# A change to a kernel

A Trainium2 kernel in raw Bass. Each change is traced through the code before it is run; then its result is given, and at the end why.

## The inputs

From the reference program:

~~~python
D_MODEL = 1024
BATCH = 1
SEQ = 1024
DEPTH = 1
CHUNK = 64
N_META = 16
D_CONV = D_MODEL
CONV_W = 3
N_FOX_HEADS = 16
FOX_HEAD_DIM = 64
D_ATT = N_FOX_HEADS * FOX_HEAD_DIM
N_GROUPS = 4
EXPERTS_PER_GROUP = 8
N_EXPERTS = N_GROUPS * EXPERTS_PER_GROUP
TOP_K_IN_GROUP = 2
D_EXPERT = 512
Q_BLOCK = 128
MOE_BLOCK = 128
EPS = 1e-6
SPLIT_SIZES = (D_CONV, D_CONV, D_CONV, D_ATT, D_ATT, D_ATT, N_FOX_HEADS, D_MODEL, D_MODEL)
IN_COLS = sum(SPLIT_SIZES)
kernel_name = "hybrid_conv_fox_hiermoe_block"
_drawn_inputs = setup_inputs
def setup_inputs(seed: int = 0) -> dict:
    key = jax.random.key(seed)
    ks = jax.random.split(key, 24)
    nrm = lambda k, shape, s: jax.random.normal(k, shape, jnp.float32) * s
    Dm = D_MODEL
    return {
        "x": nrm(ks[0], (BATCH, SEQ, Dm), 1.0),
        "meta_tokens": nrm(ks[1], (N_META, Dm), 1.0),
        "norm1_g": 1.0 + nrm(ks[2], (DEPTH, Dm), 0.02),
        "w_in": nrm(ks[3], (DEPTH, Dm, IN_COLS), Dm ** -0.5),
        "b_forget": jax.random.uniform(ks[4], (DEPTH, N_FOX_HEADS), jnp.float32, 1.0, 4.0),
        "conv_w": nrm(ks[5], (DEPTH, CONV_W, D_CONV), CONV_W ** -0.5),
        "w_conv_out": nrm(ks[6], (DEPTH, D_CONV, Dm), D_CONV ** -0.5),
        "q_norm_g": 1.0 + nrm(ks[7], (DEPTH, FOX_HEAD_DIM), 0.02),
        "k_norm_g": 1.0 + nrm(ks[8], (DEPTH, FOX_HEAD_DIM), 0.02),
        "w_att_out": nrm(ks[9], (DEPTH, D_ATT, Dm), D_ATT ** -0.5),
        "w_merge_out": nrm(ks[10], (DEPTH, Dm, Dm), Dm ** -0.5),
        "norm2_g": 1.0 + nrm(ks[11], (DEPTH, Dm), 0.02),
        "w_router_group": nrm(ks[12], (DEPTH, Dm, N_GROUPS), Dm ** -0.5),
        "b_router_group": nrm(ks[13], (DEPTH, N_GROUPS), 0.01),
        "w_router_expert": nrm(ks[14], (DEPTH, Dm, N_EXPERTS), Dm ** -0.5),
        "b_router_expert": nrm(ks[15], (DEPTH, N_EXPERTS), 0.01),
        "w_exp_gate": nrm(ks[16], (DEPTH, N_EXPERTS, Dm, D_EXPERT), Dm ** -0.5),
        "w_exp_up": nrm(ks[17], (DEPTH, N_EXPERTS, Dm, D_EXPERT), Dm ** -0.5),
        "w_exp_down": nrm(ks[18], (DEPTH, N_EXPERTS, D_EXPERT, Dm), D_EXPERT ** -0.5),
    }
def setup_inputs(seed=0):
    import zlib
    import numpy as np
    out = dict(_drawn_inputs(seed))
    spreads = {}
    factors = {'q_norm_g': 5.332, 'k_norm_g': 6.167, 'b_router_group': 5.889, 'b_router_expert': 4.175}
    for name, (base, spread) in spreads.items():
        noise = np.random.default_rng([zlib.crc32(name.encode()), seed]).standard_normal(out[name].shape)
        drawn = base * np.exp(spread * noise) if base else spread * noise
        out[name] = __import__('jax').numpy.asarray(drawn.astype(out[name].dtype))
    for name, factor in factors.items():
        out[name] = (out[name] * factor).astype(out[name].dtype)
    return out
~~~

## The kernel

This version passes the check below. Parts that the changes do not touch are left out, as marked.

~~~python
from contextlib import ExitStack
import concourse.bass as bass
from concourse import mybir
F32 = mybir.dt.float32
F32R = mybir.dt.float32r
BF16 = mybir.dt.bfloat16
I32 = mybir.dt.int32
ALU = mybir.AluOpType
ACT = mybir.ActivationFunctionType
AX = mybir.AxisListType
P = 128
BANK = 512
D = 1024
KT = D // P
SEQ = 1024
NB = SEQ // P
META = 16
L = SEQ + META
H, HD = 16, 64
NG, EPG = 4, 8
NE = NG * EPG
DE = 512
KE = DE // P
EPS = 1e-6
SLOTS = 2 * SEQ
XROWS = SLOTS + P
MAXBLK = SLOTS // P + NE - 1
NEG = -float(2 ** 100)
MROW = 96
COL = dict(B=0, C=D, U=2 * D, Q=3 * D, K=4 * D, V=5 * D, F=6 * D, GA=6 * D + H, GB=7 * D + H)
class Memory:
    def __init__(self, nc):
        self.nc = nc
        self.base = (nc.sbuf_base + 63) // 64 * 64
        self.size = nc.sbuf_top - self.base
    def at(self, name, offset, shape, dtype=F32):
        n = 4
        for s in shape[1:]:
            n *= s
        if dtype == BF16:
            n //= 2
        assert offset + n <= self.size, (name, offset + n, self.size)
        return self.nc.alloc_sbuf_tensor_at(name, shape, dtype, offset=self.base + offset)
def f32(ap):
    return ap.bitcast(F32)
def gate(eng, sem, value, passed):
    eng.wait_ge(sem, value)
    eng.sem_inc(passed, 1)
# ... lines 49 to 52 left out
def norm1(nc, mem, sem, ctx, io, hT):
    h_hi, h_lo = hT
    base = 66560
# ... lines 56 to 64 left out
    g_in, consts = sem("n1_g_in"), sem("n1_consts")
# ... lines 66 to 68 left out
    def rows(n):
# ... lines 70 to 72 left out
    with nc.Block() as block:
        @block.sync
        def _(sp):
            sp.dma_start(g_b[:], io["norm1_g"].partition_broadcast(P)).then_inc(g_in, 16)
            def load(n, s):
                r = rows(n)
                sp.wait_ge(xn_done, n + 1)
                src = io["meta_tokens"] if r == META else x_blocks[bass.ds(n, 1)].rearrange("a p d -> p (a d)")
                sp.dma_start(x_sb[s][0:r, :], src).then_inc(x_in[s], 16)
# ... lines 82 to 97 left out
        def _(act):
            def front(n, s):
# ... lines 100 to 105 left out
                act.activation(stat[0:r, 2 + s:3 + s], stat[0:r, s:s + 1], ACT.Sqrt,
                               scale=1.0 / D, bias=epsc[0:r, :]).then_inc(rms, 1)
# ... lines 108 to 155 left out
        def _(pe):
            pe.sem_inc(turned, 2)
            pe.wait_ge(consts, 3)
# ... lines 159 to 166 left out
            with pe.Fori(0, 3) as i:
                turn(2 * i + 1, 1)
# ... lines 169 to 174 stand in the diff
        self.raw = [mem.at(f"{name}_raw{i}", base + 4096 * i, [P, KT, P]) for i in range(slots)]
        base += 4096 * slots
        self.hi = [mem.at(f"{name}_whi{i}", base + 4096 * i, [P, KT, P], F32R) for i in range(slots)]
        base += 4096 * slots
        self.lo = [mem.at(f"{name}_wlo{i}", base + 4096 * i, [P, KT, P], F32R) for i in range(slots)]
        self.raw_in = [sem(f"{name}_raw_in{i}") for i in range(slots)]
        self.hi_done, self.lo_done, self.used, self.passed = (
            sem(f"{name}_{s}") for s in ("whi", "wlo", "wused", "passed"))
    def load(self, sp, source, n, s):
        gate(sp, self.lo_done, n + 1, self.passed)
        sp.dma_start(self.raw[s][:], source.rearrange("(k p) c -> p k c", p=P)).then_inc(self.raw_in[s], 16)
    def split_hi(self, act, n, s, use):
        act.wait_ge(self.raw_in[s], 16 * use + 16)
        act.wait_ge(self.used, n + 1)
        act.activation(self.hi[s][:], self.raw[s][:], ACT.Copy).then_inc(self.hi_done, 1)
# ... lines 190 to 195 left out
        last = None
# ... lines 197 to 202 left out
def conv_merge(nc, mem, sem, ctx, io, hT, cT):
    h_hi, h_lo = hT
    conv_hi_sb, conv_lo_sb = cT
    base = 132096
# ... lines 207 to 214 left out
    sga, part, sgb = c_sb, y0, y1
# ... lines 216 to 221 left out
    ones = io["onesp"]
# ... lines 223 to 230 left out
    sgb_done, part_done, part_stored, sgb_stored, passed, part_free, sgb_free = (
        sem("cm_" + s) for s in ("sgb", "part", "part_stored", "sgb_stored", "pool_passed", "part_free", "sgb_free"))
    w_in, w_conv = io["w_in"][0], io["w_conv_out"][0]
    with nc.Block() as block:
# ... lines 235 to 271 left out
        def _(act):
# ... lines 273 to 283 left out
            with act.Fori(0, KT) as m:
# ... lines 285 to 291 left out
                act.activation(y0[:], z[:, 0:SEQ], ACT.Copy,
                               scale=cw[:, bass.ds(m, 1), 0]).then_inc(y0_done, 1)
# ... lines 294 to 311 left out
        def _(dve):
# ... lines 313 to 366 left out
            def gated(m, more):
# ... lines 368 to 375 left out
                dve.sem_inc(evac[1], 1)
# ... lines 377 to 382 left out
        def _(pe):
            pe.sem_inc(forget.used, 1)
            pe.sem_inc(ring.used, 3)
# ... lines 386 to 396 left out
            with pe.Fori(0, KT) as m:
                pe.wait_ge(evac[0], m + 9)
                ring.product(pe, 3 * m + 24, 0, hT, out_of[0], halves)
                pe.wait_ge(evac[1], m + 9)
                ring.product(pe, 3 * m + 25, 1, cT, out_of[1], halves)
# ... lines 402 to 408 stand in the diff
    base = 66560
    raw = [mem.at(f"qk_raw{i}", base + 8192 * i, [P, KT // 2, BANK]) for i in range(2)]
# ... lines 411 to 424 left out
    mm = [ctx.enter_context(nc.psum_tensor(f"qk_mm{i}", [P, BANK], F32)) for i in range(3)]
    pT = [ctx.enter_context(nc.psum_tensor(f"qk_T{i}", [P, CT, P], F32)) for i in range(3)]
    raw_in = [sem(f"qk_raw_in{i}") for i in range(2)]
    names = ("whi", "wlo", "w_used", "sp_passed", "pool_passed", "mm_done", "sq_done", "summed", "rms_done",
             "rstd_done", "freed", "turned", "t_hi_done", "evac", "gains_in", "gains", "stored", "v_done", "pe_passed")
# ... lines 430 to 436 stand in the diff
        return META if t == NB else P
    def toks(t):
        return slice(t * P, t * P + rows(t))
    def turned_cols(tile, c, t, gcol):
        first = t * P if gcol == 2 else META + t * P if t < NB else 0
        return tile[:, bass.ds(c, 1), :, first:first + rows(t)].rearrange("p a ct t -> p (a ct) t")
    with nc.Block() as block:
        @block.sync
        def _(sp):
# ... lines 446 to 450 left out
            for c0, first in ((0, "Q"), (2, "K"), (4, "V")):
                with sp.Fori(0, 2) as c:
                    for half in range(2):
                        gate(sp, wlo, 8 * c + (8 * c0 + 4 * half + 4), sp_passed)
                        sp.dma_start(raw[half][:], w_cols[:, 4 * half:4 * half + 4,
                                                          bass.ds(c * BANK + COL[first], BANK)])\
                          .then_inc(raw_in[half], 16)
        @block.gpsimd
        def _(pool):
            eye, mask, maskT, sel = (io[n] for n in ("eye", "mask", "maskT", "sel"))
            for tile in (eye, mask, maskT):
                pool.memset(tile[:], 0.0).then_inc(masks, 1)
            pool.memset(sel[:], 1.0).then_inc(masks, 1)
            pool.wait_ge(masks, 4)
# ... lines 465 to 470 left out
            pool.affine_select(out=sel[:], in_=sel[:], compare_op=ALU.is_ge, fill=0.0, base=-MROW,
                               pattern=[[-2, NB]], channel_multiplier=1).then_inc(masks, 1)
            pool.wait_ge(masks, 5)
            pool.affine_select(out=sel[:], in_=sel[:], compare_op=ALU.is_ge, fill=0.0, base=MROW + 1,
                               pattern=[[2, NB]], channel_multiplier=-1)
            for name in ("q", "k"):
                n0, g0, blocks = PASSES[name]
                width = SEQ if name == "q" else L
                with pool.Fori(0, 2) as c:
                    gate(pool, evac, blocks * c + (g0 + blocks + 2), pool_passed)
# ... lines 481 to 495 stand in the diff
                    pool.wait_ge(v_done, u + 1)
                    pool.dma_start(io["v"][toks(t), c * BANK:(c + 1) * BANK],
                                   v_sb[t % 3][0:rows(t), :]).then_inc(v_stored[t % 3], 16)
                    if u >= 1:
                        pool.wait_ge(v_stored[(t - 1) % 3], 16 * (3 * ((u - 1) // 9) + ((u - 1) % 9) // 3 + 1))
                        pool.sem_inc(v_free, 1)
            pool.wait_ge(v_stored[2], 96)
        def split_hi(act, n, blocks_before):
            for k in range(KT):
                if k % 4 == 0:
                    act.wait_ge(raw_in[k // 4], 16 * n + 16)
# ... lines 507 to 510 left out
                act.activation(w_hi[:, k, :], raw[k // 4][:, k % 4, :], ACT.Copy).then_inc(whi, 1)
# ... lines 512 to 517 left out
        def _(act):
# ... lines 519 to 526 left out
            def back(g, t, c, gcol):
                act.wait_ge(turned, g + (t + 3))
                act.activation(turned_cols(t_hi, c, t, gcol), pT[t % 3][:, :, 0:rows(t)], ACT.Copy,
                               scale=gain[:, gcol:gcol + 1]).then_inc(t_hi_done, 1)
            split_hi(act, 0, None)
            act.wait_ge(gains, 1)
            for gcol, name in ((2, "q"), (1, "k")):
                n0, g0, blocks = PASSES[name]
                with act.Fori(0, 2) as c:
                    g = blocks * c + g0
                    if name == "k":
                        act.wait_ge(t_free, c + 1)
# ... lines 539 to 542 left out
                    split_hi(act, c + (n0 + 1), g + blocks)
                    front(g, blocks - 1)
                    back(g, blocks - 2, c, gcol)
                    back(g, blocks - 1, c, gcol)
# ... lines 547 to 552 stand in the diff
                    act.wait_ge(mm_done, g0 + u + 1)
                    if u >= 3:
                        act.wait_ge(v_free, u - 2)
                    act.activation(v_sb[t % 3][0:rows(t), :], mm[t % 3][0:rows(t), :],
                                   ACT.Copy).then_inc(v_done, 1)
        @block.vector
        def _(dve):
            dve.sem_inc(wlo, 8)
            dve.sem_inc(summed, 1)
            dve.sem_inc(freed, 2)
            split_lo(dve, 0)
            dve.wait_ge(gains_in, 64)
            dve.tensor_scalar(gain[:, 2:3], gain[:, 0:1], HD ** -0.5, None, ALU.mult).then_inc(gains, 1)
# ... lines 566 to 585 left out
            for gcol, name in ((2, "q"), (1, "k")):
                n0, g0, blocks = PASSES[name]
# ... lines 588 to 599 left out
        def _(pe):
# ... lines 601 to 620 left out
            def turn(g, t):
# ... lines 622 to 624 left out
                if r < P:
                    pe.sem_inc(pe_passed, 1)
# ... lines 627 to 630 left out
            for name in ("q", "k"):
                n0, g0, blocks = PASSES[name]
                with pe.Fori(0, 2) as c:
                    g = blocks * c + g0
                    for t in range(blocks):
                        product(c + n0, g, t, blocks - 1)
                        if t:
                            turn(g, t - 1)
                    turn(g, blocks - 1)
            n0, g0, blocks = PASSES["v"]
# ... lines 641 to 657 stand in the diff
    base += 8192
    o_raw, sums = ([mem.at(f"at_{n}{c}", base + 4096 * k + 2048 * c, [P, BANK]) for c in range(2)]
# ... lines 660 to 662 left out
    top3 = mem.at("at_top3", base, [P, NB, 3])
    top = mem.at("at_top", base + 96, [P, NB])
# ... lines 665 to 681 stand in the diff
    HALF0 = QB + 1
    PIECES = []
# ... lines 684 to 696 left out
        first = max(0, kb - QB * c) if kb < NB else 0
        return slice(P * first, BANK), (META if kb == NB else P), (0 if kb == NB else META + P * kb)
    def at(hp, par, n=0):
        return 2 * NBL * hp + (NBL * par + n)
# ... lines 701 to 704 left out
        first = 2 * (n - FIRST_PIECES)
        return range(first, first + 2) if 0 <= first < NPC else ()
    def pair_before(hp):
        return not isinstance(hp, int) or hp > 0
# ... lines 709 to 713 left out
        head(0, 0, first=True)
# ... lines 715 to 720 left out
    with nc.Block() as block:
        @block.sync
        def _(sp):
            with sp.Fori(0, H // 2) as hp:
                for par in range(2):
                    gate(sp, pv_done, at(hp, par - 1) + CREDIT, sp_passed)
                    v = io["v"][:, bass.ds(hp * P + par * HD, HD)]
                    cols = slice(par * HD, (par + 1) * HD)
                    sp.dma_start(v_sb[par][:, 0:NB, cols], v[0:SEQ].rearrange("(b p) d -> p b d", p=P))\
                      .then_inc(v_in[par], 16)
                    sp.dma_start(v_sb[par][0:META, NB, cols], v[SEQ:L]).then_inc(v_in[par], 16)
        @block.gpsimd
# ... lines 733 to 758 stand in the diff
                act.wait_ge(st_done, at(hp, par, n) + (CREDIT + 1))
                act.wait_ge(pv_done, at(hp, par, n) + (CREDIT - 3))
                act.activation(pt_sb[(NBL * par + n) % 4][0:r, cols], pst[n % 3][0:r, cols],
                               ACT.Exp).then_inc(exp_done, 1)
            def copy_out(hp, par, c):
# ... lines 764 to 767 left out
                act.activation(o_raw[c][o, :], po[c][o, :], ACT.Copy).then_inc(o_done, 1)
                act.activation(sums[c][o, :], po[c][other, :], ACT.Copy).then_inc(o_done, 1)
            def out_hi(hp, c):
                act.wait_ge(divided, 2 * hp + (c + 1))
                act.activation(a_hi[:, bass.ds(hp, 1), c * BANK:(c + 1) * BANK],
                               o_sb[c][:].unsqueeze(1), ACT.Copy).then_inc(o_hi, 1)
            def head(hp, par, first=False, last=False):
# ... lines 775 to 782 left out
            run(act, head)
            copy_out(H // 2 - 1, 1, 1)
            out_hi(H // 2 - 1, 0)
            out_hi(H // 2 - 1, 1)
# ... lines 787 to 793 stand in the diff
                dve.memset(v_sb[par][:, :, (1 - par) * HD:(2 - par) * HD], 1.0).then_inc(consts, 1)
            dve.wait_ge(chain, 2)
            def piece(hp, par, p):
                i, q, _, width = PIECES[p]
                dve.wait_ge(s_done, at(hp, par, p) + 1)
                dve.tensor_reduce(top3[:, i, q:q + 1], ps[p % 2][:, 0:width], AX.X, ALU.max).then_inc(max_done, 1)
            def maxima(hp, par):
                g = 8 * hp + 4 * par
                pairs = nt[:, MROW:].rearrange("p (i two) -> p two i", two=2)
                dve.wait_ge(max_done, at(hp, par, NPC))
                dve.wait_ge(chain, g + 2)
                dve.tensor_reduce(top[:], top3[:], AX.X, ALU.max).then_inc(chain, 1)
                dve.wait_ge(chain, g + 3)
                dve.tensor_scalar(ntop_hi[:], top[:], -1.0, None, ALU.mult).then_inc(chain, 1)
                dve.wait_ge(chain, g + 4)
                dve.tensor_copy(pairs[:, 0, :], f32(ntop_hi[:])).then_inc(chain, 1)
                dve.scalar_tensor_tensor(out=pairs[:, 1, :], in0=top[:], scalar=-1.0, in1=f32(ntop_hi[:]),
                                         op0=ALU.mult, op1=ALU.subtract).then_inc(chain, 1)
                dve.wait_ge(chain, g + 6)
                dve.sem_inc(nt_done, 1)
            def spread(hp, par):
                dve.wait_ge(m_turned, 2 * hp + (par + 1))
                rows = slice(MROW, MROW + MR)
                dve.tensor_tensor(qb[par][rows, :].rearrange("p (i t) -> p i t", t=P),
                                  pm[rows, 0:P].unsqueeze(1).to_broadcast([MR, NB, P]),
                                  sel[rows, :].unsqueeze(2).to_broadcast([MR, NB, P]), ALU.mult).then_inc(m_done, 1)
            def invert(hp, c, quarter):
                if quarter == 0:
                    dve.wait_ge(o_done, 8 * hp + (2 * c + 6))
                cols = slice(quarter * P, (quarter + 1) * P)
# ... lines 824 to 833 left out
            def head(hp, par, first=False, last=False):
# ... lines 835 to 857 left out
                out_lo(H // 2 - 1, c)
        @block.tensor
# ... lines 860 to 867 stand in the diff
                    pe.wait_ge(qk_in[par], 64 * hp + 64)
                need(pe, max_done, at(hp, par, p) - 1)
                out, rows = ps[p % 2][:, 0:width], slice(i * P, (i + 1) * P)
                masked = a + width == META + P * (i + 1)
                pe.matmul(out, qa[par][:, rows], ka[par][:, a:a + width], start=True, stop=False)
# ... lines 873 to 876 left out
                last.then_inc(s_done, 1)
            def scores(hp, par, n):
                c, kb = BLOCKS[n]
                cols, r, a = geometry(c, kb)
                queries = slice(c * BANK + cols.start, (c + 1) * BANK)
                if n == 0:
                    pe.wait_ge(m_done, 2 * hp + (par + 1))
                need(pe, exp_done, at(hp, par, n) - (1 if n < 2 else 2))
                if r < P:
                    pe.sem_inc(pe_passed, 1)
# ... lines 887 to 894 left out
            def values(hp, par, n):
                c, kb = BLOCKS[n]
                cols, r, _ = geometry(c, kb)
# ... lines 898 to 911 left out
            def head(hp, par, first=False, last=False):
# ... lines 913 to 929 left out
def merge(nc, mem, sem, ctx, io, aT, mT):
    m_hi, m_lo = mT
    base = 65536
    ring = WeightUnits(mem, sem, "mg", base, 2)
    base += 2 * 12288
    part = [mem.at(f"mg_part{i}", base + 4096 * i, [P, SEQ]) for i in range(2)]
# ... lines 936 to 995 left out
def residual(nc, mem, sem, ctx, io, mT, x2, logits, retired):
# ... lines 997 to 1001 left out
    base = 106496
# ... lines 1003 to 1014 left out
    py = [ctx.enter_context(nc.psum_tensor(f"rs_y{i}", [P, D], F32)) for i in range(2)]
# ... lines 1016 to 1025 left out
    with nc.Block() as block:
# ... lines 1027 to 1075 left out
        def _(dve):
# ... lines 1077 to 1081 left out
            def front(t):
                dve.wait_ge(y_done, t + 1)
                dve.wait_ge(x_in[t % 2], 16 * (t // 2) + 16)
                for c in range(2):
                    cols = slice(c * BANK, (c + 1) * BANK)
# ... lines 1087 to 1107 left out
        def _(pe):
            def product(t):
                for k in range(KT):
# ... lines 1111 to 1114 left out
                    for c in range(2):
                        cols = slice(c * BANK, (c + 1) * BANK)
                        rows = slice(t * P, (t + 1) * P)
# ... lines 1118 to 1120 left out
            def route(t):
                pe.wait_ge(xn_done, t + 1)
                if t:
                    pe.wait_ge(tlo_done, t)
                for k in range(KT):
                    last = pe.transpose(pT[:, k, :], xn[t % 2][:, k * P:(k + 1) * P], ident[:])
                last.then_inc(turned, 1)
# ... lines 1128 to 1138 left out
            for t in range(1, NB):
                product(t)
                if t >= 2:
                    score(t - 2)
                route(t - 1)
# ... lines 1144 to 1150 stand in the diff
        t = mem.at("rt_" + name, offset[0], [P, *shape], dtype)
        n = 4
# ... lines 1153 to 1158 left out
    before, pidx, pidx128 = tile("before", P), tile("pidx", 1), tile("pidx128", 1)
# ... lines 1160 to 1166 left out
    tot, pos, hit = tile("tot", NB, NE), tile("pos", NB, NE), tile("hit", NB, NE)
    pre = tile("pre", NB + 1, NE)
    inc, start, nblk, bend, bst, lo, ind, rowv = (tile(n, NE) for n in ("inc", "start", "nblk", "bend", "bst", "lo", "ind", "rowv"))
    destf, tabf, tabi = tile("destf", 2, NB), tile("tabf", 4), tile("tabi", 4, dtype=I32)
    zero = tile("zero", 1, dtype=I32)
# ... lines 1172 to 1180 stand in the diff
        return ap.unsqueeze(2).to_broadcast([P, ap.shape[1], n])
    with nc.Block() as block:
        @block.sync
        def _(sp):
            sp.wait_ge(iotas, 7)
            sp.dma_start(io["tokens"][SLOTS:XROWS, :], zero[:]).then_inc(zeroed, 16)
            sp.wait_ge(tab_done, 1)
            sp.dma_start(io["tab"], tabi[:]).then_inc(tab_stored, 16)
            sp.wait_ge(tab_stored, 16)
            sp.dma_start(table[:], io["tab"][0:MAXBLK + 1, :].rearrange("(o p) c -> o (p c)", o=1)).then_inc(tab_in, 16)
# ... lines 1191 to 1193 left out
        def _(pool):
            pool.iota(iot[:], pattern=[[0, NB], [-1, NE]], base=NE, channel_multiplier=0).then_inc(iotas, 1)
            pool.iota(iot4[:], pattern=[[0, NB], [-1, NG]], base=NG, channel_multiplier=0).then_inc(iotas, 1)
            pool.iota(iotj[:], pattern=[[1, NE]], base=0, channel_multiplier=0).then_inc(iotas, 1)
            pool.iota(iot8[:], pattern=[[P, NB], [0, NE]], base=0, channel_multiplier=0).then_inc(iotas, 1)
            pool.iota(iotp[:], pattern=[[0, 1]], base=0, channel_multiplier=1).then_inc(iotas, 1)
            pool.memset(zero[:], 0).then_inc(iotas, 1)
            pool.iota(ids[:], pattern=[[P, NB]], base=0, channel_multiplier=1)
            pool.memset(before[:], 1.0).then_inc(consts, 1)
# ... lines 1203 to 1208 stand in the diff
            act.activation(e4[:], d4[:], ACT.Exp).then_inc(e4_done, 1)
            act.wait_ge(dm_done, 1)
            act.activation(em[:], dm[:], ACT.Exp).then_inc(em_done, 1)
        @block.vector
        def _(dve):
            count = [0]
            def link(ins):
                count[0] += 1
                ins.then_inc(chain, 1)
                dve.wait_ge(chain, count[0])
            dve.wait_ge(iotas, 7)
# ... lines 1220 to 1223 left out
            dve.tensor_tensor(d4[:], lg, wide(gmax[:], NG), ALU.subtract).then_inc(d4_done, 1)
            dve.wait_ge(d4_done, 1)
# ... lines 1226 to 1244 left out
            dve.tensor_tensor(dm[:], m2[:], m1[:], ALU.subtract).then_inc(dm_done, 1)
            dve.tensor_tensor(both[:], oh1[:], oh2[:], ALU.add).then_inc(both_done, 1)
            dve.wait_ge(e4_done, 1)
            link(dve.tensor_reduce(gsum[:], e4[:], AX.X, ALU.add))
            dve.wait_ge(em_done, 1)
# ... lines 1250 to 1252 left out
            dve.wait_ge(ranked, 1)
# ... lines 1254 to 1258 left out
            link(dve.tensor_tensor_scan(inc[:], ones[:, 0:NE], total, 0.0, ALU.mult, ALU.add))
            link(dve.tensor_tensor(start[:], inc[:], total, ALU.subtract))
            link(dve.tensor_tensor(pos[:], p_rank[:, 0:NB * NE].rearrange("p (b e) -> p b e", b=NB),
                                   pre[:, 0:NB, :], ALU.add))
            link(dve.tensor_tensor(pos[:], pos[:], start[:].unsqueeze(1).to_broadcast([P, NB, NE]), ALU.add))
# ... lines 1264 to 1270 stand in the diff
            link(dve.tensor_tensor(bst[:], bend[:], nblk[:], ALU.subtract))
            link(dve.tensor_scalar(lo[:], bst[:], pidx[:], None, ALU.is_le))
# ... lines 1273 to 1286 left out
            dve.tensor_copy(tabi[:], tabf[:]).then_inc(tab_done, 1)
        @block.tensor
        def _(pe):
            pe.wait_ge(both_done, 1)
# ... lines 1291 to 1297 stand in the diff
    w_hi = [mem.at(f"ex_whi{i}", unit_at[i], [P, 2 * HALF], F32R) for i in range(3)]
    w_lo = [mem.at(f"ex_wlo{i}", unit_at[3 + i], [P, 2 * HALF], F32R) for i in range(3)]
# ... lines 1300 to 1302 left out
    base = 106496 + 16384 * 5
    x_sb = mem.at("ex_x", base, [P, D])
    y_sb = mem.at("ex_y", base + 4096, [P, D])
    h_hi = mem.at("ex_hhi", base + 8192, [P, KE, P], F32R)
    h_lo = mem.at("ex_hlo", base + 10240, [P, KE, P], F32R)
# ... lines 1308 to 1310 left out
    p_gate, p_up = (ctx.enter_context(nc.psum_tensor("ex_p" + n, [P, DE], F32)) for n in ("gate", "up"))
    p_y = ctx.enter_context(nc.psum_tensor("ex_py", [P, D], F32))
    p_xT = ctx.enter_context(nc.psum_tensor("ex_pxT", [P, KT, P], F32))
    p_hT = ctx.enter_context(nc.psum_tensor("ex_phT", [P, KE, P], F32))
# ... lines 1315 to 1324 stand in the diff
    def order(unit, b, last=False):
        if unit != DOWN and isinstance(b, int) and b == 0:
            return 2 * unit
        return 6 * b + (4 if last else (-2, 0, 8)[unit])
    def entry(eng, b, column, most):
        at = slice(4 * b + column, 4 * b + column + 1) if isinstance(b, int) else bass.ds(4 * b + column, 1)
        return eng.value_load(table[0:1, at], min_val=0, max_val=most)
# ... lines 1332 to 1343 left out
    def blocks(eng):
        return eng.value_load(table[0:1, 2:3], min_val=SLOTS // P - 2, max_val=MAXBLK - 2) + 2
# ... lines 1346 to 1353 stand in the diff
                    w = io[("w_exp_gate", "w_exp_up", "w_exp_down")[unit]][0][bass.ds(e, 1)]
                    w = w.rearrange("o (s k p) c -> s p (o k) c", s=2, p=P)[s]
                    dst = raw[2 * unit + s][:].rearrange("p (k c) -> p k c", c=D if unit == DOWN else DE)
                    sp.dma_start(dst, w).then_inc(raw_in[2 * unit + s], 16)
# ... lines 1358 to 1360 left out
            load(UP, 0, e)
            load(DOWN, 0, e)
            e = entry(sp, 1, 0, NE - 1)
            load(GATE, 1, e)
# ... lines 1365 to 1380 stand in the diff
            def load_x(b):
                first = entry(pool, b, 1, SLOTS)
                if not (isinstance(b, int) and b == 0):
                    gate(pool, x_turned, b, pool_passed)
                pool.dma_start(slot_token[:], io["tokens"][bass.ds(first, P), :]).then_inc(token_in, 16)
                pool.wait_ge(token_in, 16 * b + 16)
                move_rows(pool, b, lambda n: pool.indirect_dma_start(
                    x_sb[0:n, :], None, io["xn"],
                    bass.IndirectOffsetOnAxis(ap=slot_token[0:n, :], axis=0)).then_inc(x_in, 16))
            def store_y(b):
                row = entry(pool, b, 1, SLOTS)
# ... lines 1392 to 1396 left out
                pool.sem_inc(y_free, 1)
# ... lines 1398 to 1452 left out
        def _(dve):
            def split(unit, b, last=False):
                for s in range(2):
                    dve.wait_ge(whi, order(unit, b, last) + (s + 1))
                    cols = slice(s * HALF, (s + 1) * HALF)
# ... lines 1458 to 1499 left out
        def _(pe):
            def product(unit, b, x, outs, final=False):
                kt = KE if unit == DOWN else KT
                for k in range(kt):
                    if k % (kt // 2) == 0:
                        pe.wait_ge(wlo, order(unit, b, final) + (2 * k // kt + 1))
                    for i, out in enumerate(outs):
                        cols = slice((k * len(outs) + i) * BANK, (k * len(outs) + i + 1) * BANK)
# ... lines 1508 to 1575 left out
def program(nc, io, upto=99):
    mem = Memory(nc)
    for name, rows, cols in (("qa", P, SEQ), ("qb", HD + 4, SEQ), ("ka", HD, L), ("kb", HD + 4, L)):
        io[name] = nc.dram_tensor(name + "_scratch", [H, rows, cols], F32R).ap()
    scratch = dict(v=[L, D], part=[KT, P, SEQ], sgb=[KT, P, SEQ],
                   xn=[SEQ, D], ys=[XROWS, D])
    io["tokens"] = nc.dram_tensor("tokens_scratch", [XROWS, 1], I32).ap()
    io["tab"] = nc.dram_tensor("tab_scratch", [P, 4], I32).ap()
    for name, shape in scratch.items():
        io[name] = nc.dram_tensor(name + "_scratch", shape, F32).ap()
    with ExitStack() as ctx:
        retired = ExitStack()
        first = []
        def sem(name):
            return ctx.enter_context(nc.semaphore(name))
        def early_sem(name):
            if name.endswith("stored"):
                return sem(name)
            first.append(retired.enter_context(nc.semaphore(name)))
# ... lines 1595 to 1602 left out
        h_hi = mem.at("h_hi", 0, [P, KT, L], F32R)
        h_lo = mem.at("h_lo", 33280, [P, KT, L], F32R)
        with ExitStack() as c:
            norm1(nc, mem, early_sem, c, io, (h_hi, h_lo))
        if upto < 1:
            return
        c_hi = mem.at("c_hi", 66560, [P, KT, SEQ], F32R)
        c_lo = mem.at("c_lo", 99328, [P, KT, SEQ], F32R)
        with ExitStack() as c:
# ... lines 1612 to 1625 stand in the diff
        m_lo = mem.at("m_lo", 175104, [P, KT, SEQ], F32R)
        with ExitStack() as c:
            merge(nc, mem, sem, c, io, (a_hi, a_lo), (m_hi, m_lo))
# ... lines 1629 to 1631 left out
        logits = mem.at("logits", 140800, [P, NB, NG + NE])
        with ExitStack() as c:
            residual(nc, mem, sem, c, io, (m_hi, m_lo), x2, logits, first)
        retired.close()
        if upto < 6:
            return
# ... lines 1638 to 1650 stand in the diff
            combine(nc, mem, sem, c, io, dest, weights, x2)
_INS = ['x', 'meta_tokens', 'norm1_g', 'w_in', 'b_forget', 'conv_w', 'w_conv_out', 'q_norm_g', 'k_norm_g',
# ... lines 1653 to 1660 left out
    arrays, io = {}, {}
# ... lines 1662 to 1664 left out
        io[name] = nc.dram_tensor(f"in_{name}_dram", a.shape, _mybir.dt.from_np(a.dtype), kind="ExternalInput").ap()
# ... lines 1666 to 1669 left out
~~~

## The check

Each version is built for the chip and then run in the instruction-level simulator with its race detector on. The run must end, and the outputs must be finite and agree with the reference within bounds. A version can fail by a data race, a semaphore race, a deadlock, NaN or inf, wrong values, a read of memory that it has not written, or a refusal by the build. The simulator fills memory that was never written with NaN and refuses most reads of bytes that still belong to an earlier tile. The race detector takes semaphore waits and drains, with what follows from them, as order. Queue order serves between TensorE's matmuls and transposes, except in the row-tile case below; on another engine it does not order a compute instruction's write after an earlier compute instruction's read, whatever the distance. It also counts as data races, when nothing orders them, two engines on one PSUM bank and 32-partition quadrant, reads included; two matmuls from different row tiles of one tiling mode into one bank and quadrant; and two Pool instructions in which different Q7 cores both read or both write the same 16 partitions, the cores being counted from each operand's start partition. A wait on an engine's compute instruction covers its earlier compute instructions. Most reads of SBUF or PSUM bytes last written under another tensor's name are refused, padding included.

## Change 1, to the kernel above

~~~diff
--- before.py
+++ after.py
@@ -169,6 +169,29 @@
                 turn(2 * i + 2, 0)
             turn(7, 1)
             turn(8, 0)
+class HeadTiles:
+    def __init__(self, mem, sem):
+        base = 115712
+        self.tiles = {}
+        for name, rows, cols in (("qa", P, SEQ), ("qb", MROW + 2 * NB, SEQ), ("ka", P, L), ("kb", MROW + 2 * NB, L)):
+            self.tiles[name] = [mem.at(f"at_{name}{i}", base + 4160 * i, [rows, cols], F32R) for i in range(2)]
+            base += 8320
+        self.loaded = [sem(f"at_qk_in{i}") for i in range(2)]
+        self.rows_done = sem("at_rows")
+    def constant_rows(self, act, ones):
+        for par in range(2):
+            qb, kb = self.tiles["qb"][par], self.tiles["kb"][par]
+            act.activation(qb[HD:MROW, :], ones[HD:MROW, 0:SEQ], ACT.Copy, scale=0.0)
+            act.activation(kb[HD:MROW, :], ones[HD:MROW, :], ACT.Copy, scale=0.0)
+            last = act.activation(kb[MROW:MROW + 2 * NB, :], ones[MROW:MROW + 2 * NB, :], ACT.Copy)
+        last.then_inc(self.rows_done, 1)
+    def load(self, pool, io, head, par):
+        head = slice(head, head + 1) if isinstance(head, int) else bass.ds(head, 1)
+        k_hi = io["ka"][head].rearrange("a d t -> (a d) t").unsqueeze(0).to_broadcast([2, HD, L])
+        pool.dma_start(self.tiles["ka"][par][:], k_hi).then_inc(self.loaded[par], 16)
+        for name, rows in (("qa", P), ("qb", HD + 4), ("kb", HD + 4)):
+            pool.dma_start(self.tiles[name][par][0:rows, :], io[name][head].rearrange("a d t -> (a d) t"))\
+                .then_inc(self.loaded[par], 16)
 class WeightUnits:
     def __init__(self, mem, sem, name, base, slots):
         self.slots = slots
@@ -402,7 +425,7 @@
                 pe.wait_ge(evac[2], 9)
                 pe.wait_ge(sgb_done, m + 1)
                 ring.product(pe, 3 * m + 26, 2, hT, out_of[2], halves)
-def qkv(nc, mem, sem, ctx, io, hT):
+def qkv(nc, mem, sem, ctx, io, hT, heads):
     h_hi, h_lo = hT
     HPC = BANK // HD
     CT = BANK // P
@@ -430,7 +453,7 @@
     (whi, wlo, w_used, sp_passed, pool_passed, mm_done, sq_done, summed, rms_done,
      rstd_done, freed, turned, t_hi_done, evac, gains_in, gains, stored, v_done, pe_passed) = (sem("qk_" + n) for n in names)
     v_stored = [sem(f"qk_v_stored{i}") for i in range(3)]
-    v_free, t_free, masks = sem("qk_v_free"), sem("qk_t_free"), sem("qk_masks")
+    v_free, t_free, masks, tiles_free = (sem("qk_" + n) for n in ("v_free", "t_free", "masks", "tiles_free"))
     w_cols = io["w_in"][0].rearrange("(k p) c -> p k c", p=P)
     PASSES = dict(q=(0, 0, NB), k=(2, 2 * NB, NB + 1), v=(4, 2 * NB + 2 * (NB + 1), NB + 1))
     def rows(t):
@@ -481,15 +504,19 @@
                     places = ((("qa", 0, t_hi), ("qa", HD, t_lo), ("qb", 0, t_hi)) if name == "q" else
                               (("ka", 0, t_hi), ("kb", 0, t_lo)))
                     for part, row, tile in places:
-                        heads = io[part][:, row:row + HD, :].rearrange("(c ct h) d t -> h c d ct t", c=2, h=2)
+                        by_half = io[part][:, row:row + HD, :].rearrange("(c ct h) d t -> h c d ct t", c=2, h=2)
                         for h in range(2):
-                            pool.dma_start(heads[h, bass.ds(c, 1)].rearrange("a d ct t -> (a d) ct t"),
+                            pool.dma_start(by_half[h, bass.ds(c, 1)].rearrange("a d ct t -> (a d) ct t"),
                                            tile[h * HD:(h + 1) * HD, bass.ds(c, 1), :, 0:width]
                                            .rearrange("p a ct t -> p (a ct) t")).then_inc(stored, 16)
                     if name == "q":
                         pool.wait_ge(stored, 96 * c + 96)
                         pool.sem_inc(t_free, 1)
             pool.wait_ge(stored, 320)
+            pool.sem_inc(tiles_free, 1)
+            pool.wait_ge(heads.rows_done, 1)
+            for par in range(2):
+                heads.load(pool, io, par, par)
             for c in range(2):
                 for t in range(NB + 1):
                     u = 9 * c + t
@@ -547,6 +574,9 @@
             n0, g0, blocks = PASSES["v"]
             for c in range(2):
                 for t in range(blocks):
+                    if c == 1 and t == 1:
+                        act.wait_ge(tiles_free, 1)
+                        heads.constant_rows(act, io["onesp"])
                     if c == 0 and t == blocks - 1:
                         split_hi(act, n0 + 1, g0 + blocks)
                     u = blocks * c + t
@@ -641,17 +671,14 @@
             for c in range(2):
                 for t in range(blocks):
                     product(n0 + c, g0 + blocks * c, t, blocks - 1, v=blocks * c + t)
-def attention(nc, mem, sem, ctx, io, aT):
+def attention(nc, mem, sem, ctx, io, aT, heads):
     a_hi, a_lo = aT
     QB = BANK // P
     CROW = HD
     MR = 2 * NB
     base = 65536
-    tiles = {}
-    for name, rows, cols in (("qa", P, SEQ), ("qb", MROW + MR, SEQ), ("ka", P, L), ("kb", MROW + MR, L)):
-        tiles[name] = [mem.at(f"at_{name}{i}", base + 4160 * i, [rows, cols], F32R) for i in range(2)]
-        base += 8320
-    qa, qb, ka, kb_sb = (tiles[n] for n in ("qa", "qb", "ka", "kb"))
+    qa, qb, ka, kb_sb = (heads.tiles[n] for n in ("qa", "qb", "ka", "kb"))
+    qk_in = heads.loaded
     v_sb = [mem.at(f"at_v{i}", base + 4608 * i, [P, NB + 1, P]) for i in range(2)]
     base += 9216
     pt_sb = [mem.at(f"at_pt{i}", base + 2048 * i, [P, BANK]) for i in range(4)]
@@ -665,17 +692,15 @@
     ntop_hi = mem.at("at_ntop_hi", base + 128, [P, NB], F32R)
     nt = mem.at("at_nt", base + 160, [P, MROW + MR])
     eye, mask, maskT, sel = (io[n] for n in ("eye", "mask", "maskT", "sel"))
-    zero = mem.at("at_zero", base + 1408, [P, L])
     ident = io["ident"]
     ps = [ctx.enter_context(nc.psum_tensor(f"at_s{i}", [P, BANK], F32)) for i in range(2)]
     pst = [ctx.enter_context(nc.psum_tensor(f"at_st{i}", [P, BANK], F32)) for i in range(3)]
     po = [ctx.enter_context(nc.psum_tensor(f"at_o{c}", [P, BANK], F32)) for c in range(2)]
     pm = ctx.enter_context(nc.psum_tensor("at_m", [P, BANK], F32))
-    qk_in = [sem(f"at_qk_in{i}") for i in range(2)]
     v_in = [sem(f"at_v_in{i}") for i in range(2)]
-    names = ("consts", "rows", "s_done", "max_done", "chain", "nt_done", "m_turned", "m_done", "st_done",
+    names = ("consts", "s_done", "max_done", "chain", "nt_done", "m_turned", "m_done", "st_done",
              "exp_done", "pv_done", "o_done", "inverted", "divided", "o_hi", "o_lo", "sp_passed", "pool_passed", "pe_passed")
-    (consts, rows_done, s_done, max_done, chain, nt_done, m_turned, m_done, st_done,
+    (consts, s_done, max_done, chain, nt_done, m_turned, m_done, st_done,
      exp_done, pv_done, o_done, inverted, divided, o_hi, o_lo, sp_passed, pool_passed, pe_passed) = (sem("at_" + n) for n in names)
     BLOCKS = [(c, kb) for c in range(2) for kb in [*range(QB * (c + 1)), NB]]
     NBL = len(BLOCKS)
@@ -733,26 +758,13 @@
         def _(pool):
             def load(hp, par):
                 gate(pool, st_done, at(hp, par - 1) + CREDIT, pool_passed)
-                head = bass.ds(2 * hp + par, 1)
-                k_hi = io["ka"][head].rearrange("a d t -> (a d) t").unsqueeze(0).to_broadcast([2, HD, L])
-                pool.dma_start(ka[par][:], k_hi).then_inc(qk_in[par], 16)
-                for dst, name in ((qa[par][:], "qa"), (qb[par][0:CROW + 4, :], "qb"), (kb_sb[par][0:CROW + 4, :], "kb")):
-                    if name == "qb" and not pair_before(hp):
-                        pool.wait_ge(rows_done, 1)
-                    pool.dma_start(dst, io[name][head].rearrange("a d t -> (a d) t")).then_inc(qk_in[par], 16)
+                heads.load(pool, io, 2 * hp + par, par)
             def head(hp, par, first=False, last=False):
-                if not last:
+                if not (first or last):
                     load(*after(hp, par))
-            load(0, 0)
             run(pool, head)
         @block.scalar
         def _(act):
-            act.wait_ge(consts, 1)
-            for par in range(2):
-                act.activation(qb[par][CROW:MROW, :], zero[CROW:MROW, 0:SEQ], ACT.Copy)
-                act.activation(kb_sb[par][CROW:MROW, :], zero[CROW:MROW, :], ACT.Copy)
-                last = act.activation(kb_sb[par][MROW:MROW + MR, :], io["onesp"][MROW:MROW + MR, :], ACT.Copy)
-            last.then_inc(rows_done, 1)
             def exp(hp, par, n):
                 c, kb = BLOCKS[n]
                 cols, r, _ = geometry(c, kb)
@@ -787,7 +799,6 @@
         @block.vector
         def _(dve):
             dve.sem_inc(o_lo, 2)
-            dve.memset(zero[:], 0.0).then_inc(consts, 1)
             dve.memset(top3[:], NEG).then_inc(chain, 1)
             dve.memset(nt[:], 0.0).then_inc(chain, 1)
             for par in range(2):
@@ -860,8 +871,7 @@
         def _(pe):
             pe.sem_inc(st_done, CREDIT)
             pe.sem_inc(pv_done, CREDIT)
-            pe.wait_ge(rows_done, 1)
-            pe.wait_ge(consts, 3)
+            pe.wait_ge(consts, 2)
             def piece(hp, par, p):
                 i, q, a, width = PIECES[p]
                 if p == 0:
@@ -1144,7 +1154,12 @@
             score(NB - 2)
             route(NB - 1)
             score(NB - 1)
-def route(nc, mem, sem, ctx, io, logits, dest, weights, table, ids):
+def scatter_tokens(pool, io, dest, ids, blocks, scattered):
+    for t in blocks:
+        for c in range(2):
+            pool.indirect_dma_start(io["tokens"], bass.IndirectOffsetOnAxis(ap=dest[:, c, t:t + 1], axis=0),
+                                    ids[:, t:t + 1], None).then_inc(scattered, 16)
+def route(nc, mem, sem, ctx, io, logits, dest, weights, table, ids, scattered):
     W = 2 ** 100
     offset = [0]
     def tile(name, *shape, dtype=F32):
@@ -1172,9 +1187,9 @@
     ones = io["onesp"]
     p_rank = ctx.enter_context(nc.psum_tensor("rt_rank", [P, BANK], F32))
     p_tot = ctx.enter_context(nc.psum_tensor("rt_tot", [P, BANK], F32))
-    names = ("chain", "consts", "iotas", "d4_done", "e4_done", "dm_done", "em_done", "both_done", "ranked", "tab_done",
+    names = ("chain", "consts", "iotas", "d4_done", "e4_done", "dm_done", "em_done", "both_done", "ranked", "dest_done", "tab_done",
              "tab_stored", "tab_in", "zeroed")
-    (chain, consts, iotas, d4_done, e4_done, dm_done, em_done, both_done, ranked, tab_done,
+    (chain, consts, iotas, d4_done, e4_done, dm_done, em_done, both_done, ranked, dest_done, tab_done,
      tab_stored, tab_in, zeroed) = (sem("rt_" + n) for n in names)
     lg, le = logits[:, :, 0:NG], logits[:, :, NG:NG + NE]
     def wide(ap, n):
@@ -1203,6 +1218,8 @@
             pool.wait_ge(consts, 1)
             pool.affine_select(out=before[:], in_=before[:], compare_op=ALU.is_gt, fill=0.0, base=0,
                                pattern=[[1, P]], channel_multiplier=-1).then_inc(iotas, 1)
+            pool.wait_ge(dest_done, 1)
+            scatter_tokens(pool, io, dest, ids, range(NB // 2), scattered)
         @block.scalar
         def _(act):
             act.wait_ge(d4_done, 1)
@@ -1264,7 +1281,7 @@
             for c, oh in enumerate((oh1, oh2)):
                 link(dve.tensor_tensor(hit[:], oh[:], pos[:], ALU.mult))
                 link(dve.tensor_reduce(destf[:, c, :], hit[:], AX.X, ALU.add))
-            link(dve.tensor_copy(dest[:], destf[:]))
+            dve.tensor_copy(dest[:], destf[:]).then_inc(dest_done, 1)
             link(dve.tensor_tensor(hit[:], total.unsqueeze(1).to_broadcast([P, NB, NE]), step128[:], ALU.is_gt))
             link(dve.tensor_reduce(nblk[:], hit[:].rearrange("p b e -> p e b"), AX.X, ALU.add))
             link(dve.tensor_tensor_scan(bend[:], ones[:, 0:NE], nblk[:], 0.0, ALU.mult, ALU.add))
@@ -1291,7 +1308,7 @@
             rhs = both[:].rearrange("p b e -> p (b e)")
             pe.matmul(p_rank[:, 0:NB * NE], before[:], rhs, start=True, stop=True)
             pe.matmul(p_tot[:, 0:NB * NE], ones[:, 0:P], rhs, start=True, stop=True).then_inc(ranked, 1)
-def experts(nc, mem, sem, ctx, io, dest, table, ids):
+def experts(nc, mem, sem, ctx, io, dest, table, ids, scattered):
     HALF = KT // 2 * DE
     raw = [mem.at(f"ex_raw{i}", 4 * HALF * i, [P, HALF]) for i in range(6)]
     unit_at = [49152, *(106496 + 16384 * i for i in range(5))]
@@ -1315,10 +1332,10 @@
     raw_in = [sem(f"ex_raw_in{i}") for i in range(6)]
     names = ("x_in", "whi", "wlo", "gate_done", "up_done", "down_done", "x_turned", "x_hi", "x_lo", "silu_done",
              "h_done", "h_turned", "h_hi", "h_lo", "y0_done", "y1_done", "stored", "y_free", "passed", "pool_passed",
-             "scattered", "token_in", "x_clear")
+             "token_in", "x_clear")
     (x_in, whi, wlo, gate_done, up_done, down_done, x_turned, xhi_done, xlo_done, silu_done,
      h_done, h_turned, hhi_done, hlo_done, y0_done, y1_done, stored, y_free, passed, pool_passed,
-     scattered, token_in, x_clear) = (
+     token_in, x_clear) = (
         sem("ex_" + n) for n in names)
     GATE, UP, DOWN = 0, 1, 2
     products = ((GATE, gate_done), (UP, up_done), (DOWN, down_done))
@@ -1346,8 +1363,12 @@
     with nc.Block() as block:
         @block.sync
         def _(sp):
-            def load(unit, b, e):
+            earlier = [(4, -2), (5, -2), (0, 0), (1, 0), (2, 1), (3, 1)]
+            def load(unit, b, e, throttle=False):
                 for s in range(2):
+                    if throttle:
+                        buffer, distance = earlier[2 * unit + s]
+                        gate(sp, raw_in[buffer], 16 * b + (16 * distance + 16), passed)
                     if not (isinstance(b, int) and b == 0):
                         before = order(unit, 0) if isinstance(b, int) and b == 1 else order(unit, b - 1)
                         gate(sp, wlo, before + s + 1, passed)
@@ -1365,16 +1386,13 @@
             load(UP, 1, e)
             with sp.Fori(2, n) as b:
                 e = entry(sp, b, 0, NE - 1)
-                load(GATE, b, e)
-                load(UP, b, e)
-                load(DOWN, b - 1, entry(sp, b - 1, 0, NE - 1))
+                load(GATE, b, e, throttle=True)
+                load(UP, b, e, throttle=True)
+                load(DOWN, b - 1, entry(sp, b - 1, 0, NE - 1), throttle=True)
             load(DOWN, n - 1, entry(sp, n - 1, 0, NE - 1))
         @block.gpsimd
         def _(pool):
-            for t in range(NB):
-                for c in range(2):
-                    pool.indirect_dma_start(io["tokens"], bass.IndirectOffsetOnAxis(ap=dest[:, c, t:t + 1], axis=0),
-                                            ids[:, t:t + 1], None).then_inc(scattered, 16)
+            scatter_tokens(pool, io, dest, ids, range(NB // 2, NB), scattered)
             pool.sem_inc(y_free, 1)
             pool.wait_ge(scattered, 16 * 2 * NB)
             pool.wait_ge(x_clear, 1)
@@ -1612,14 +1630,15 @@
             conv_merge(nc, mem, early_sem, c, io, (h_hi, h_lo), (c_hi, c_lo))
         if upto < 2:
             return
+        heads = HeadTiles(mem, sem)
         with ExitStack() as c:
-            qkv(nc, mem, sem, c, io, (h_hi, h_lo))
+            qkv(nc, mem, sem, c, io, (h_hi, h_lo), heads)
         if upto < 3:
             return
         a_hi = mem.at("a_hi", 0, [P, KT, SEQ], F32R)
         a_lo = mem.at("a_lo", 32768, [P, KT, SEQ], F32R)
         with ExitStack() as c:
-            attention(nc, mem, sem, c, io, (a_hi, a_lo))
+            attention(nc, mem, sem, c, io, (a_hi, a_lo), heads)
         if upto < 4:
             return
         m_hi = mem.at("m_hi", 142336, [P, KT, SEQ], F32R)
@@ -1638,13 +1657,14 @@
         dest = mem.at("dest", 207872, [P, 2, NB], I32)
         weights = mem.at("weights", 207936, [P, 2, NB])
         table = mem.at("table", 205824, [1, 4 * (MAXBLK + 1)], I32)
+        scattered = sem("slot_tokens_scattered")
         ids = mem.at("ids", 207872 - 4 * NB, [P, NB], I32)
         with ExitStack() as c:
-            route(nc, mem, sem, c, io, logits, dest, weights, table, ids)
+            route(nc, mem, sem, c, io, logits, dest, weights, table, ids, scattered)
         if upto < 7:
             return
         with ExitStack() as c:
-            experts(nc, mem, sem, c, io, dest, table, ids)
+            experts(nc, mem, sem, c, io, dest, table, ids, scattered)
         if upto < 8:
             return
         with ExitStack() as c:
~~~

### Trace

1. The diff, hunk by hunk.
   - A new `HeadTiles` class places `at_qa/qb/ka/kb` from 115712 in steps of 4160 bytes. It also adds semaphores `at_qk_in0/1` and `at_rows`, `constant_rows` on ScalarE, and `load` on the Pool queue.
   - `qkv` takes `heads` and gains semaphore `qk_tiles_free`. Its local `heads` becomes `by_half`.
   - The Pool queue in `qkv` gains an inc of `tiles_free`, a wait on `rows_done` and the two head loads, all before the V loop.
   - ScalarE in `qkv` gains a wait on `tiles_free` and `constant_rows`, at `c == 1 and t == 1` of the V loop.
   - `attention` loses its own tiles, `at_zero`, the zero memset, the constant-row copies and the first loads. `consts` drops from 3 to 2.
   - `route` issues half of the token scatters after the new `dest_done`, and `scattered` moves up to `program`.
   - `experts` gets a throttle on `raw_in` for weight loads, plus the remaining scatters.

2. Where do the early tiles lie while `qkv` still runs? The printed part of `qkv` starts at 66560 with two `raw` buffers of 8192, which gives 82944. The layout after that is left out. If `w_hi` and `w_lo` take 16384 each (8 × 512 × 4), they end at exactly 115712. The tiles span 4 × 8320 = 33280 bytes, to 148992, and 33280 is also the size of a `[P, 2, 4, 1040]` fp32 tile. So they appear to lie on `t_hi`, which fits the name `tiles_free`.

3. Is `t_hi` dead by then? Stores count 3 × 2 × 16 = 96 per Q pass and 2 × 2 × 16 = 64 per K pass, so 192 + 128 = 320 in total. `pool.wait_ge(stored, 320)` precedes `pool.sem_inc(tiles_free, 1)`, so every store has read its source. The stores were themselves gated on `evac`. ScalarE's wait on `tiles_free` then orders its constant writes after them, so the reuse of memory is ordered.

4. Do the constant rows and the loads collide? `constant_rows` writes rows 64:96 of `qb` and `kb`, and 96:112 of `kb`. `load` then writes rows 0:68. The overlap, 64:68, is ordered by `pool.wait_ge(heads.rows_done, 1)`. The inc rides on the last of six in-order ScalarE activations, so one inc covers them all. Start partitions 64 and 96 suit 32 and 16 rows. `scale=0.0` on ones gives 0.

5. Who supplies `rows_done`, and can the Pool queue wait for it at that place? Its only increment is `last.then_inc(self.rows_done, 1)`, reached from ScalarE under `if c == 1 and t == 1`. With `blocks` = 9 that is u = 10, so ScalarE must first finish V blocks u = 0 to 9.

6. Run ScalarE's V loop by hand.
   - u = 0, 1, 2: it waits on `mm_done` only and writes `v_sb[0]`, `v_sb[1]`, `v_sb[2]`, bringing `v_done` to 3.
   - u = 3: `if u >= 3: act.wait_ge(v_free, u - 2)` asks for `v_free` >= 1.
   - u = 9: it would ask for 7.
   - Only after that comes u = 10 with `tiles_free` and `constant_rows`.

7. Who increments `v_free`? The printed line is the Pool queue's `pool.sem_inc(v_free, 1)`, under `if u >= 1`, after the store of u and a wait on the store of u − 1. The first increment comes at Pool's u = 1. Could there be a primed value? The counts rule it out: `v_free` = 1 means block 0 is stored, which is exactly what u = 3 needs to reuse slot 0. A primed 1 would let ScalarE overwrite a slot still being stored.

8. Run the Pool queue by hand. It passes `stored` >= 320, increments `tiles_free` to 1, and stops at `pool.wait_ge(heads.rows_done, 1)` with `rows_done` = 0. The V loop, with its `v_done` waits, stores and `v_free` increments, stands after that wait on the same instruction stream. Pool therefore stores no V block, and `v_free` stays 0.

9. Close the cycle. ScalarE stands at u = 3 waiting for `v_free` >= 1. Pool stands before its V loop waiting for `rows_done` >= 1. ScalarE would give `rows_done` at u = 10, and Pool would give `v_free` after `rows_done`. Each stream has its own program counter, as the Trainium skill's architecture overview says, and meets the others only through semaphores, so neither can step past its wait. TensorE then stalls too once its `mm` banks are not freed. No schedule avoids this, since both orders are fixed in program text.

10. Could an unseen line release it? Lines 512 to 526 and 566 to 585 are left out. A `v_free` increment there would break the slot count of step 7 in the kernel that passed. `rows_done` is a new name inside `HeadTiles`, with no other increment in the diff.

11. Attention, briefly. `consts` now has two increments, the ones memsets for `par` 0 and 1, matching `pe.wait_ge(consts, 2)`. Each `load` adds 4 × 16 = 64 to `qk_in[par]`, matching `64 * hp + 64`. Skipping `first` in `head` drops the load of (0, 1), which `qkv` now issues. These counts agree.

12. The route scatters. `dest_done` rides on the copy into `dest`, and the next chained instruction rewrites `hit`, whose reader was linked. The scatters add up to 8 × 2 × 16 = 256, equal to `16 * 2 * NB`. `ids` comes from an earlier Pool iota, before the memset that signals `consts`, and Pool waits for `consts`. The zeroing DMA writes rows from SLOTS on, apart from the scattered rows.

13. The throttle at b = 2.
    - GATE asks `raw_in[4]` >= 32 − 32 + 16 = 16, given by DOWN 0.
    - UP asks `raw_in[0]` >= 48, given by GATE 0, 1, 2.
    - DOWN, called with b − 1 = 1, asks `raw_in[2]` >= 16 + 32 = 48, given by UP 0, 1, 2.
    - At a general b each asked load is already issued on the same queue, so this adds no cycle.

14. Weighing. The memory reuse, the counts in `attention`, the scatters and the throttle hold on the printed lines. The one fault is certain on every schedule: Pool's wait on `rows_done` stands before the V stores that ScalarE needs seven times over before it can produce `rows_done`. The forecast is a hang in `qkv`, with ScalarE at u = 3 of the V pass and Pool at `rows_done`, before any output is written.

Verdict before the run: it deadlocks (chance of passing: 3 in 100).

### Result

The version deadlocked.

~~~text
DeadlockException: Deadlock detected!
simulate(): machine quiescent with 49 timeline(s) still parked — deadlock:
  core 0 I-1503: parked on SemWait { wait: SyncWait { sync_type: semaphore, id: 143, ant_name: Some("at_rows"), wait_mode: sem_ge_imm, wait_value: Some(1), wait_reg: None }, receive_overhead_ns: 8 }
  core 0 I-1974: parked on SemWait { wait: SyncWait { sync_type: semaphore, id: 168, ant_name: Some("qk_v_free"), wait_mode: sem_ge_imm, wait_value: Some(1), wait_reg: None }, receive_overhead_ns: 8 }
  core 0 I-2481: parked on SemWait { wait: SyncWait { sync_type: semaphore, id: 146, ant_name: Some("qk_whi"), wait_mode: sem_ge_imm, wait_value: Some(41), wait_reg: None }, receive_overhead_ns: 7 }
[cut]
~~~

## Trying a fix

Steps 5 to 9 found it: the message parks one wait on `at_rows` >= 1 (Pool) and another on `qk_v_free` >= 1 (ScalarE, u = 3). `heads.rows_done` must be awaited only after the V stores that free ScalarE's way to u = 10.

~~~diff
--- before.py
+++ after.py
@@ -515,9 +515,10 @@
             pool.wait_ge(stored, 320)
             pool.sem_inc(tiles_free, 1)
-            pool.wait_ge(heads.rows_done, 1)
-            for par in range(2):
-                heads.load(pool, io, par, par)
             for c in range(2):
                 for t in range(NB + 1):
+                    if c == 1 and t == 1:
+                        pool.wait_ge(heads.rows_done, 1)
+                        for par in range(2):
+                            heads.load(pool, io, par, par)
                     u = 9 * c + t
                     pool.wait_ge(v_done, u + 1)
~~~

Pool now stores blocks 0 to 9 first, bringing `v_free` to 9, while ScalarE needs 7 for u = 9 and nothing more before `constant_rows`. `tiles_free` still comes before the V loop, so no cycle remains, and the loads still follow 320 and `rows_done`. Their counts are unchanged. The remaining risks were hidden by the hang: the tiles' overlap with left-out `qkv` buffers, and the early scatters beside the zeroing DMA in `route`. They weigh moderately. Chance of passing: 83 in 100.

The patched version passed the check.

The run confirms that the ring is gone and shows no race at the early tiles or scatters; it was not run on a chip. The patch cures the fault, since Pool reaches the wait with `v_free` at 9. Given up is any overlap of the head loads with the stores of V blocks 0 to 8; the store of block 9 has been issued but not awaited, so it may still be in flight. Calling `constant_rows` before ScalarE's V loop should also break the ring, but that was not run, and it rests on left-out lines that feed `evac`. The throttle and the early scatters were not tested alone.

## Why change 1 failed

The rule comes from the code: a stream does not pass an unmet wait, so a wait must not precede what its producer needs.

Before the change, the constant rows and the first loads stood in `attention`, after the block of `qkv`. ScalarE made the rows there after `consts` alone, which VectorE supplied, so no V store stood behind the wait.

A chip would hang too (not run): the debugging page of the Trainium skill lists unsatisfiable semaphore waits as a cause.

The trace in hindsight. The forecast of a hang was right, and steps 5 to 9 decided it. Recounted, the other numbers hold: 192 + 128 = 320 as the count of `stored` (20 DMAs of 16 each), seven `v_free` waits for u = 3 to 9, 256 for the scatters, 16, 48 and 48 for the throttle at b = 2.

Step 2 guessed the place of `t_hi` from left-out lines, and step 11's dropped load of (0, 1) rests on the unprinted `after`. Step 10's doubt about an unseen release is settled by the two parked waits. The patched version's pass also supports the closures of steps 3, 4 and 11 to 13, whose code it keeps, as far as the simulator shows.

To carry over. When a new semaphore wait is put on one engine, run the producing engine up to its increment. Check that every count it awaits on the way can be reached, directly or through other engines, without anything that stands behind the new wait.
